# A change to a kernel

A Trainium2 kernel in raw Bass. Each change is traced through the code before it is run; then its result is given, and at the end why.

## The inputs

From the reference program:

~~~python
D_MODEL = 1024
BATCH = 1
SEQ = 256
DEPTH = 2
CONV_CH = D_MODEL // 2
CONV_WIDTH = 31
NSA_HEADS = 8
NSA_KV_HEADS = 2
HEAD_DIM = (D_MODEL // 2) // NSA_HEADS
CMP_BLOCK = 32
CMP_STRIDE = 16
CMP_HIDDEN = 256
SEL_BLOCK = 64
SEL_TOP_N = 16
WINDOW = 512
Q_BLOCK = 128
FORCE_SCORE = 1e4
SHORT_CONV_WIDTH = 3
MEM_LEN = 256
XA_HEADS = 4
XA_HEAD_DIM = D_MODEL // XA_HEADS
N_GROUPS = 4
EXPERTS_PER_GROUP = 8
N_EXPERTS = N_GROUPS * EXPERTS_PER_GROUP
EXPERT_HIDDEN = D_MODEL // 2
EXPERT_TOP_K = 2
DISPATCH_ROWS = 256
DN_ALPHA = (2 * DEPTH) ** 0.25
DN_BETA = (8 * DEPTH) ** -0.25
LN_EPS = 1e-5
NEG_INF = -1e30
KV_COLS = NSA_KV_HEADS * HEAD_DIM
EVEN_SPLIT_SIZES = (CONV_CH, CONV_CH, NSA_HEADS * HEAD_DIM, KV_COLS, KV_COLS, KV_COLS, KV_COLS, KV_COLS, KV_COLS, 3 * NSA_HEADS)
EVEN_IN_COLS = sum(EVEN_SPLIT_SIZES)
kernel_name = 'hybrid_conformer_nsa_shortconv_hmoe'
~~~

The reference program's inputs, by name, type and shape:

~~~text
x: float32 [1, 256, 1024]
mem: float32 [1, 256, 1024]
mem_wk: float32 [1024, 1024]
mem_wv: float32 [1024, 1024]
ev_w_in: float32 [1, 1024, 2328]
ev_conv_w: float32 [1, 31, 512]
ev_conv_b: float32 [1, 512]
ev_cnorm_g: float32 [1, 512]
ev_cnorm_b: float32 [1, 512]
ev_cmp_pe_k: float32 [1, 32, 64]
ev_cmp_w1_k: float32 [1, 2048, 256]
ev_cmp_w2_k: float32 [1, 256, 64]
ev_cmp_pe_v: float32 [1, 32, 64]
ev_cmp_w1_v: float32 [1, 2048, 256]
ev_cmp_w2_v: float32 [1, 256, 64]
ev_w_out: float32 [1, 1024, 1024]
od_w_in: float32 [1, 1024, 3072]
od_conv_w: float32 [1, 3, 1024]
od_w_out: float32 [1, 1024, 1024]
ln_mix_g: float32 [2, 1024]
ln_mix_b: float32 [2, 1024]
xa_wq: float32 [2, 1024, 1024]
xa_wo: float32 [2, 1024, 1024]
ln_xa_g: float32 [2, 1024]
ln_xa_b: float32 [2, 1024]
moe_wg: float32 [2, 1024, 4]
moe_bg: float32 [2, 4]
moe_we: float32 [2, 1024, 4, 8]
moe_be: float32 [2, 4, 8]
moe_w1: float32 [2, 32, 1024, 512]
moe_w3: float32 [2, 32, 1024, 512]
moe_w2: float32 [2, 32, 512, 1024]
ln_ffn_g: float32 [2, 1024]
ln_ffn_b: float32 [2, 1024]
~~~

## The kernel

This version passes the check below. Parts that the changes do not touch are left out, as marked.

~~~python
from contextlib import ExitStack
import concourse.bass as bass
from concourse import mybir
F32 = mybir.dt.float32
BF16 = mybir.dt.bfloat16
U32 = mybir.dt.uint32
I32 = mybir.dt.int32
ACT = mybir.ActivationFunctionType
ALU = mybir.AluOpType
AX = mybir.AxisListType.X
P = 128
D = 1024
S = 256
TT = S // P
KC = D // P
DEPTH = 2
# ... lines 17 to 21 left out
HD = (D // 2) // HEADS
CMP_STRIDE = 16
NCMP = (S - 32) // CMP_STRIDE + 1
XH = 4
# ... lines 26 to 35 stand in the diff
GELU_A = 0.044715
GELU_B = 0.7978845608028654
LN_COUNT = 3 * DEPTH
C_CB, C_CG, C_CN, C_OD, C_PK, C_PV, C_ALL = 0, 4, 8, 12, 36, 52, 68
class Steps:
    def __init__(self, eng, sem):
        self.eng, self.sem, self.n = eng, sem, 0
    def mark(self, ins):
        ins.then_inc(self.sem, 1)
        self.n += 1
        return self.n
    def wait(self, n=None):
        self.eng.wait_ge(self.sem, self.n if n is None else n)
    def do(self, ins):
        self.mark(ins)
        self.wait()
def program(nc, T, out):
    ctx = ExitStack()
    with ctx:
        def sb(name, shape, dt=F32):
            return ctx.enter_context(nc.sbuf_tensor(name, shape, dt))
        def sem(name):
            return ctx.enter_context(nc.semaphore(name))
        ring = sb("ring", [P, RING, 4096])
# ... lines 60 to 63 left out
        oT = sb("oT", [P, KC, S])
        mem_kT = sb("mem_kT", [P, KC, S])
        mem_v = sb("mem_v", [P, TT, D])
        gb = sb("gb", [P, 2, D])
# ... lines 68 to 74 stand in the diff
        probT = sb("probT", [P, 2, 2, TT, S])
        z = prob[:, 0:1, :, :].rearrange("p o a (b s) -> p (o a) b s", b=2)
        ghid, gtmp = probT[0:64, 0, 0, 0, :], probT[0:64, 0, 0, 1, :]
# ... lines 78 to 86 left out
        ident = sb("ident", [P, P])
# ... lines 88 to 95 left out
        zero16 = sb("zero16", [P, 512], BF16)
        half = sb("half", [P, TT])
        iota = sb("iota", [P, CAP])
        eps = sb("eps", [P, 1])
        round_caps = sb("round_caps", [P, ROUNDS - 1])
# ... lines 101 to 112 left out
        ohg = sb("ohg", [P, TT, NG])
        esel = sb("esel", [P, TT, 8])
        etmp = sb("etmp", [P, TT, NG, EPG])
# ... lines 116 to 126 stand in the diff
            for names, sizes in shapes:
                n = 1
                for x_ in sizes:
                    n *= x_
                v_ = flat[:, at:at + n]
                at += n
                if len(sizes) > 1:
# ... lines 134 to 148 stand in the diff
        mv = sb("mv", [P, TT, 2])
        rstd = sb("rstd", [P, TT, 1])
        esum = sb("esum", [P, TT, NG])
        vare = sb("vare", [P, TT, 1])
        banks = [ctx.enter_context(nc.psum_tensor(f"bank{i}", [P, 512], F32)) for i in range(8)]
        loaded = [sem(f"loaded{i}") for i in range(RING)]
# ... lines 155 to 197 left out
        rounds_ready = sem("rounds_ready")
        held_over = sem("held_over")
        shift_done = [sem(f"shift_done{L}") for L in range(DEPTH)]
        class Family:
            def __init__(self, name):
                self.w1_used = sem(f"{name}_w1_used")
                self.hid_done = sem(f"{name}_hid_done")
# ... lines 205 to 211 stand in the diff
                self.y_done = sem(f"{name}_y_done")
                self.y_ready = sem(f"{name}_y_ready")
                self.scattered = sem(f"{name}_scattered")
                self.disp_built = sem(f"{name}_disp_built")
                self.disp_gated = sem(f"{name}_disp_gated")
                self.gather_done = sem(f"{name}_gather_done")
                self.gathered = sem(f"{name}_gathered")
        main = Family("first")
        over = [Family(f"more{L}") for L in range(DEPTH)]
        slot_of, slot_uses, slot_last = {}, [0] * RING, [None] * RING
        order = []
        bank_of, fills, rotation = {}, [0] * 8, [0]
        moe_base = []
        def slot(key):
            return ring[:, slot_of[key][0], :]
        def wait_loaded(eng, key):
            s, n = slot_of[key]
            eng.wait_ge(loaded[s], 16 * n)
        def claim(pe, key, bank=None):
            b = rotation[0] if bank is None else bank
            if bank is None:
                rotation[0] = (b + 1) % 8
            if fills[b]:
                pe.wait_ge(bank_drained[b], fills[b])
            fills[b] += 1
            bank_of[key] = (b, fills[b])
            return banks[b]
        def filled(ins, key):
            ins.then_inc(bank_filled[bank_of[key][0]], 1)
        def wait_filled(eng, key):
            b, n = bank_of[key]
            eng.wait_ge(bank_filled[b], n)
            return banks[b]
        def drained(ins, key):
            ins.then_inc(bank_drained[bank_of[key][0]], 1)
# ... lines 247 to 256 stand in the diff
        def _(sp):
            at = [0]
            def load(key, dst_view, src):
                s = at[0] % RING
                at[0] += 1
                last = slot_last[s]
                if last is not None:
                    sp.wait_ge(last[0], last[1])
# ... lines 265 to 268 left out
                sp.dma_start(dst_view(ring[:, s, :]), src).then_inc(loaded[s], 16)
# ... lines 270 to 275 left out
            sp.dma_start(x[:, :, :], T["x"][0].rearrange("(t p) d -> p t d", p=P)).then_inc(x_loaded, 16)
            load_cols("av", T["ev_w_in"][0], 0)
            load_cols("ag", T["ev_w_in"][0], 512)
            sp.dma_start(rows1[0:TAPS * CC, :], T["ev_conv_w"][0].rearrange("j (c p) -> (j c) p", p=P)).then_inc(rows_loaded, 16)
            for c, n in ((C_CB, "ev_conv_b"), (C_CG, "ev_cnorm_g"), (C_CN, "ev_cnorm_b")):
                sp.dma_start(rows2[c:c + CC, :], T[n][0].rearrange("(c p) -> c p", p=P)).then_inc(rows_loaded, 16)
            sp.dma_start(rows2[C_OD:C_OD + 24, :], T["od_conv_w"][0].rearrange("j (c p) -> (j c) p", p=P)).then_inc(rows_loaded, 16)
            for c, n in ((C_PK, "ev_cmp_pe_k"), (C_PV, "ev_cmp_pe_v")):
                sp.dma_start(rows2[c:c + 16, :], T[n][0].rearrange("(j l) d -> j (l d)", l=2)).then_inc(rows_loaded, 16)
            sp.dma_start(gb[:, :, :], T["mem"][0].rearrange("(t p) d -> p t d", p=P)).then_inc(mem_loaded, 16)
# ... lines 286 to 289 left out
            load_cols("mk1", T["mem_wk"], 512)
            for b, n in enumerate(("ev_cmp_w1_k", "ev_cmp_w1_v")):
                load(f"c{b}", lambda r: r.rearrange("p (j n) -> p j n", j=16),
                     T[n][0].rearrange("(j p) n -> p j n", p=P))
            load_cols("mv0", T["mem_wv"], 0)
# ... lines 295 to 301 stand in the diff
                    load_out("wo_mix0a", T["ev_w_out"][0], 0)
                    load_out("wo_mix0b", T["ev_w_out"][0], 512)
                else:
                    for h in range(2):
                        for part, c0 in (("c", D), ("h", 2 * D), ("b", 0)):
                            load_cols(f"od_{part}{h}", T["od_w_in"][0], c0 + 512 * h)
                    load_out("wo_mix1a", T["od_w_out"][0], 0)
                    load_out("wo_mix1b", T["od_w_out"][0], 512)
                for h in range(2):
                    load_cols(f"xq{L}{h}", T["xa_wq"][L], 512 * h)
                for h in range(2):
                    load_out(f"xo{L}{'ab'[h]}", T["xa_wo"][L], 512 * h)
# ... lines 314 to 338 stand in the diff
                sp.dma_start(out[0, t * P:(t + 1) * P, :], x[:, t, :]).then_inc(stored, 16)
            sp.wait_ge(stored, 16 * TT)
        @block.tensor
        def _(pe):
            mm = nc.tensor.matmul
# ... lines 344 to 351 left out
            def transposed(key, src):
                for t in range(TT):
                    for h in range(2):
                        ps = claim(pe, (key, t, h))
                        if key[0] == "n" and h == 0:
                            if t == 1 or key[1] % 3 == 2:
                                keep_warm(ps, (20, 10)[t])
                            pe.wait_ge(n_ready, 2 * key[1] + t + 1)
# ... lines 360 to 363 left out
            def wait_xT(key):
                for t in range(TT):
                    for h in range(2):
                        wait_drained(pe, (key, t, h))
# ... lines 368 to 577 left out
            for L in range(DEPTH):
# ... lines 579 to 652 left out
                for t in range(TT):
                    for h in range(2):
                        wait_drained(pe, (("n", 3 * L + 1), t, h))
                    for k in range(KC):
# ... lines 657 to 666 stand in the diff
                ps = claim(pe, ("pos", L))
                keep_warm(ps, 15)
                pe.wait_ge(mask_ready, L + 1)
                mm(ps[:, 0:NE], tri[:, :], mask[:, 0, :], start=True, stop=True)
                mm(ps[:, NE:2 * NE], tri[:, :], mask[:, 1, :], start=True, stop=False)
                mm(ps[:, NE:2 * NE], ones[:, :], mask[:, 0, :], start=False, stop=True)
                mm(ps[:, 64:64 + NE], ones[:, :], mask[:, 0, :], start=True, stop=False)
                filled(mm(ps[:, 64:64 + NE], ones[:, :], mask[:, 1, :], start=False, stop=True), ("pos", L))
                pe.wait_ge(bank_drained[7], fills[7])
                keep_warm(banks[7], 6)
# ... lines 677 to 785 stand in the diff
            eng.wait_ge(gb_loaded, 32 * (i + 1))
            if i < LN_COUNT - 1:
                for h in range(2):
                    wait_filled(eng, (("n", i), t, h))
            else:
                eng.wait_ge(n_ready, 2 * i + t + 1)
            st.do(ops.tensor_tensor(x[:, t, :], x[:, t, :], gb[:, 0, :], ALU.mult))
            ops.tensor_tensor(x[:, t, :], x[:, t, :], gb[:, 1, :], ALU.add).then_inc(x_ready[t], 1)
        def norm_dve(st, v, i):
            if i == 0:
                v.wait_ge(small_loaded, 16 * 12)
            def stats(t):
# ... lines 798 to 809 stand in the diff
                v.wait_ge(ln_rstd, 2 * i + t + 1)
                nc.vector.tensor_scalar(x[:, t, :], x[:, t, :], mv[:, t, 0:1], rstd[:, t, :], ALU.subtract, ALU.mult).then_inc(n_ready, 1)
            def to_xT(t):
# ... lines 813 to 818 left out
                drained(nc.vector.tensor_tensor(o, o, lngT[:, i, 1, 4:8].unsqueeze(2).to_broadcast([P, 4, P]), ALU.add), (("n", i), t, 1))
# ... lines 820 to 832 left out
        def norm_act(a, i):
            for t in range(TT):
                ps = wait_filled(a, (("n", i), t, 0))
                for k in range(4):
                    ins = nc.scalar.activation(xT[:, k, t * P:(t + 1) * P], ps[:, k * P:(k + 1) * P], ACT.Identity,
                                               scale=lngT[:, i, 0, k:k + 1], bias=lngT[:, i, 1, k:k + 1])
                drained(ins, (("n", i), t, 0))
        @block.vector
        def _(v):
            st = Steps(v, dve_step)
            tt, ts, stt, cp = nc.vector.tensor_tensor, nc.vector.tensor_scalar, nc.vector.scalar_tensor_tensor, nc.vector.tensor_copy
            nc.vector.memset(zero16[:, :], 0.0).then_inc(zero_ready, 1)
# ... lines 845 to 852 stand in the diff
                for h in range(2):
                    if h:
                        ps = wait_filled(v, (("x",), t, h))
                        drained(cp(xT[:, 4 * h:4 * h + 4, t * P:(t + 1) * P], ps[:, :].rearrange("p (k s) -> p k s", k=4)), (("x",), t, h))
            ps = wait_filled(v, ("cols",))
            ts(cw[:, 0:TAPS * CC], ps[:, 0:TAPS * CC], 0.5, None, ALU.mult)
            drained(cp(cols[:, :], ps[:, P:P + C_ALL]), ("cols",))
            wait_drained(v, ("cols",))
            for c in range(CC):
                v.wait_ge(sig_ready, c + 1)
                ps = banks[bank_of[("a", c)][0]]
                drained(stt(out=aT[:, c, PAD:PAD + S], in0=scr[:, c % 2, :], scalar=1.0, in1=ps[:, 0:S], op0=ALU.add, op1=ALU.mult), ("a", c))
            for t in range(TT):
                ps = wait_filled(v, (("mem",), t, 1))
                drained(cp(memT[:, 4:8, t * P:(t + 1) * P], ps[:, :].rearrange("p (k s) -> p k s", k=4)), (("mem",), t, 1))
# ... lines 868 to 877 left out
            for k in range(TAPS):
                for c in range(CC):
                    w = cw[:, k * CC + c:k * CC + c + 1]
                    src = aT[:, c, k:k + S]
# ... lines 882 to 989 left out
            for L in range(DEPTH):
# ... lines 991 to 1037 left out
                cp(topf[:, :, 0, :], topi[:, :, 0, :]).then_inc(gexp_in, 1)
# ... lines 1039 to 1054 left out
                tt(rs[:, 2, :], top[:, :, 1, 1], top[:, :, 1, 0], ALU.subtract).then_inc(eexp_in, 1)
# ... lines 1056 to 1061 left out
                mk = mask[:, :, :].rearrange("p t (g e) -> p t g e", g=NG)
                for t in range(TT):
                    ins = tt(mk[:, t, :, :], ohg[:, t, :].unsqueeze(2).to_broadcast([P, NG, EPG]),
                             esel[:, t, :].unsqueeze(1).to_broadcast([P, NG, EPG]), ALU.mult)
# ... lines 1066 to 1093 stand in the diff
                st.do(tt(rs[:, 4, :], rs[:, 4, :], rs[:, 1, :], ALU.mult))
                st.do(nc.vector.reciprocal(rs[:, 4, :], rs[:, 4, :]))
                st.do(tt(rs[:, 5, :], rs[:, 4, :], rs[:, 3, :], ALU.mult))
# ... lines 1097 to 1099 left out
                v.wait_ge(mask_ready, L + 1)
                st.do(tt(esel[:, :, :], e01[:, 0, :, :], e01[:, 1, :, :], ALU.add))
                for t in range(TT):
# ... lines 1103 to 1165 stand in the diff
            st = Steps(a, act_step)
            act, cp = nc.scalar.activation, nc.scalar.copy
            for t in range(TT):
                ps = wait_filled(a, (("x",), t, 0))
                drained(cp(xT[:, 0:4, t * P:(t + 1) * P], ps[:, :].rearrange("p (k s) -> p k s", k=4)), (("x",), t, 0))
            for c in range(CC):
# ... lines 1172 to 1174 left out
                act(scr[:, c % 2, :], ps[:, S:2 * S], ACT.Tanh, scale=0.5).then_inc(sig_ready, 1)
            for t in range(TT):
                ps = wait_filled(a, (("mem",), t, 0))
                drained(cp(memT[:, 0:4, t * P:(t + 1) * P], ps[:, :].rearrange("p (k s) -> p k s", k=4)), (("mem",), t, 0))
            a.wait_ge(consts_ready, 2)
            cp(causal16[:, :], causal[:, :])
            cp(ident16[:, :], ident[:, :]).then_inc(masks16_ready, 1)
            for j in range(2):
                ps = wait_filled(a, ("q", j))
                drained(nc.scalar.mul(qT[:, 2 * j:2 * j + 2, :], ps[:, :].rearrange("p (c s) -> p c s", c=2), HD ** -0.5), ("q", j))
            ps = wait_filled(a, ("z",))
            zp = ps[:, :].rearrange("p (b s) -> p b s", b=2)
            for g in range(2):
                gg = slice(g * HD, (g + 1) * HD)
                cp(z[0:HD, :, g, :], zp[gg, :, :]).then_inc(z_ready, 1)
                cp(z[HD:P, :, g, 0:S - 1], zp[gg, :, 1:S]).then_inc(z_ready, 1)
            ps = wait_filled(a, ("k",))
            a.wait_ge(z_ready, 4)
            a.sem_inc(bank_drained[bank_of[("z",)][0]], 1)
# ... lines 1194 to 1196 left out
            drained(ins, ("k",))
# ... lines 1198 to 1252 left out
            for L in range(DEPTH):
                if L == 1:
                    for c in range(KC):
# ... lines 1256 to 1258 left out
                        cp(scr[:, c % 2, :], ps[:, 0:S]).then_inc(od_c, 1)
# ... lines 1260 to 1262 left out
                for j in range(4):
                    ps = wait_filled(a, ("xq", L, j))
                    drained(cp(qxT[:, 2 * j:2 * j + 2, :], ps[:, :].rearrange("p (c s) -> p c s", c=2)), ("xq", L, j))
                def xexps(h):
# ... lines 1267 to 1272 left out
                    drained(act(prob[:, h % 2, 1, 0:S], ps[:, S:2 * S], ACT.Exp, bias=stat[:, o + 1:o + 2], accum_out=stat[:, o + 3:o + 4]), ("xs", L, h))
                def evac_xo(h):
                    ps = wait_filled(a, ("xo", L, h))
                    drained(cp(oT[:, 2 * h:2 * h + 2, :], ps[:, :].rearrange("p (c s) -> p c s", c=2)), ("xo", L, h))
# ... lines 1277 to 1285 left out
                for t in range(TT):
                    ins = act(esum[:, t, :], g8[:, t, 0:NG], ACT.Exp, bias=rs[:, 0, t:t + 1], accum_out=rs[:, 1, t:t + 1])
                    if t == 0:
                        st.mark(ins)
                ins.then_inc(gexp, 1)
# ... lines 1291 to 1321 stand in the diff
        def _(g):
            st = Steps(g, pool_step)
            ms, sel = nc.gpsimd.memset, nc.gpsimd.affine_select
            st.do(ms(ident[:, :], 0.0))
# ... lines 1326 to 1328 left out
            def small(dst, src):
                g.dma_start(dst, src).then_inc(small_loaded, 16)
# ... lines 1331 to 1335 left out
            for m in range(2):
                for s, n in enumerate(("ln_mix", "ln_xa", "ln_ffn")):
                    dst = lngT[:, :, m, :].rearrange("p (l s) k -> p s l k", s=3)[:, s, :, :]
                    g.dma_start(dst, T[f"{n}_{'gb'[m]}"].rearrange("l (p k) -> p l k", k=KC)).then_inc(small_loaded, 16)
            g.dma_start(rbias[:, :, 0:NG], T["moe_bg"].unsqueeze(0).to_broadcast([P, DEPTH, NG])).then_inc(bias_loaded, 16)
            g.dma_start(rbias[:, :, NG:NG + NE], T["moe_be"].rearrange("l g e -> l (g e)").unsqueeze(0).to_broadcast([P, DEPTH, NE])).then_inc(bias_loaded, 16)
# ... lines 1342 to 1393 left out
~~~

## The check

Each version is built for the chip and then run in the instruction-level simulator with its race detector on. The run must end, and the outputs must be finite and agree with the reference within bounds. A version can fail by a data race, a semaphore race, a deadlock, NaN or inf, wrong values, a read of memory that it has not written, or a refusal by the build. The simulator fills memory that was never written with NaN and refuses most reads of bytes that still belong to an earlier tile. The race detector takes semaphore waits and drains, with what follows from them, as order. Queue order serves between TensorE's matmuls and transposes, except in the row-tile case below; on another engine it does not order a compute instruction's write after an earlier compute instruction's read, whatever the distance. It also counts as data races, when nothing orders them, two engines on one PSUM bank and 32-partition quadrant, reads included; two matmuls from different row tiles of one tiling mode into one bank and quadrant; and two Pool instructions in which different Q7 cores both read or both write the same 16 partitions, the cores being counted from each operand's start partition. A wait on an engine's compute instruction covers its earlier compute instructions. Most reads of SBUF or PSUM bytes last written under another tensor's name are refused, padding included.

## Change 1, to the kernel above

~~~diff
--- before.py
+++ after.py
@@ -26,10 +26,12 @@
 NG = 4
 EPG = 8
 NE = NG * EPG
-CAP = 64
-PAIRS = NE // 2
+CAP = 32
+Q = 4
 ROUNDS = S // CAP
 RING = 6
+SETS = RING // 3
+TURNS = NE // SETS
 ALPHA = (2 * DEPTH) ** 0.25
 EPS = 1e-5
 NEG = -1e30
@@ -68,7 +70,7 @@
         qT = sb("qT", [P, CC, S])
         aT = sb("aT", [P, CC, PAD + S])
         kT = sb("kT", [P, 2, 2 * S])
-        xgT = kT[:, :, :].rearrange("p a b -> p (a b)").rearrange("p (k s) -> p k s", k=KC)
+        xgT = kT[:, :, :].rearrange("p a b -> p (a b)")[:, 0:KC * CAP].rearrange("p (k s) -> p k s", k=KC)
         blocks = sb("blocks", [P, 2, 16, 2, 16])
         v_sb = sb("v_sb", [P, TT, 2, P])
         prob = sb("prob", [P, 2, 2, 2 * S])
@@ -116,11 +118,11 @@
         e01 = sb("e01", [P, 2, TT, EPG])
         rs = sb("rs", [P, 8, TT])
         mask = sb("mask", [P, TT, NE])
-        place = sb("place", [P, TT, NE + 2])
-        gate = sb("gate", [P, TT, NE + 2])
-        counts = sb("counts", [P, 4, PAIRS])
-        rounds = sb("rounds", [P, PAIRS, 2], I32)
-        shifted = sb("shifted", [P, TT, 2])
+        place = sb("place", [P, TT, NE])
+        gate = sb("gate", [P, TT, NE])
+        counts = sb("counts", [P, 4, NE])
+        rounds = sb("rounds", [P, NE, 2], I32)
+        shifted = sb("shifted", [P, TT, 1])
         def carve(t, shapes):
             flat = t[:].rearrange({3: "p a b -> p (a b)", 4: "p a b c -> p (a b c)", 5: "p a b c d -> p (a b c d)"}[len(t.shape)])
             at, found = 0, []
@@ -134,15 +136,15 @@
                     v_ = v_.rearrange(f"p ({names}) -> p {names}", **dict(zip(names.split(), sizes)))
                 found.append(v_)
             return found
-        hid, hidT, th, u512 = carve(probT, [("n", (512,)), ("c s", (4, P)), ("n", (512,)), ("n", (512,))])
+        hid, hidT, th, glu = carve(probT, [("n", (P,)), ("c s", (4, CAP)), ("n", (P,)), ("n", (P,))])
         y, comb, disp, dispg = carve(prob, [
-            ("n", (D,)),
+            ("n", (D // Q,)),
             ("n", (S,)),
-            ("t e s", (TT, 2, CAP)),
-            ("t e s", (TT, 2, CAP))])
-        more_disp, more_dispg = carve(blocks, [("t e s", (TT, 2, CAP)), ("t e s", (TT, 2, CAP))])
-        (more_xgT,) = carve(qT, [("k s", (KC, P))])
-        (more_y,) = carve(aT, [("n", (D,))])
+            ("t s", (TT, CAP)),
+            ("t q s", (TT, Q, CAP))])
+        more_disp, more_dispg = carve(blocks, [("t s", (TT, CAP)), ("t q s", (TT, Q, CAP))])
+        (more_xgT,) = carve(qT, [("k s", (KC, CAP))])
+        (more_y,) = carve(aT, [("n", (D // Q,))])
         more_comb = scr[:, 0, :]
         u = sb("u", [P, S])
         bn = sb("bn", [P, TT, 2, 6])
@@ -205,7 +207,6 @@
                 self.tanh_done = sem(f"{name}_tanh_done")
                 self.glu_done = sem(f"{name}_glu_done")
                 self.hidden_ready = sem(f"{name}_hidden_ready")
-                self.hidT_done = sem(f"{name}_hidT_done")
                 self.hidT_ready = sem(f"{name}_hidT_ready")
                 self.comb_done = sem(f"{name}_comb_done")
                 self.comb_ready = sem(f"{name}_comb_ready")
@@ -247,10 +248,10 @@
         def wait_drained(eng, key):
             b, n = bank_of[key]
             eng.wait_ge(bank_drained[b], n)
-        def load_rounds(eng, pair):
-            at_ = rounds[0:1, bass.ds(pair, 1), :] if not isinstance(pair, int) else rounds[0:1, pair:pair + 1, :]
+        def load_rounds(eng, e):
+            at_ = rounds[0:1, bass.ds(e, 1), :] if not isinstance(e, int) else rounds[0:1, e:e + 1, :]
             n = eng.value_load(at_[:, 0, 0:1], min_val=0, max_val=ROUNDS - 1)
-            before = eng.value_load(at_[:, 0, 1:2], min_val=0, max_val=8)
+            before = eng.value_load(at_[:, 0, 1:2], min_val=0, max_val=TT * S // CAP)
             return n, before
         block = ctx.enter_context(nc.Block())
         @block.sync
@@ -295,7 +296,7 @@
             load_cols("mv1", T["mem_wv"], 512)
             PARTS = (("moe_w1", "w1_used"), ("moe_w3", "hid_done"), ("moe_w2", "y_done"))
             def expert_weights(name, L, i, j):
-                w = T[name][L].rearrange("(i j) a b -> i j a b", j=2)[i, j]
+                w = T[name][L].rearrange("(i j) a b -> i j a b", j=SETS)[i, j]
                 return w.rearrange("(p k) n -> p (k n)", p=P)
             for L in range(DEPTH):
                 if L == 0:
@@ -314,25 +315,27 @@
                 for s in range(RING):
                     if slot_last[s] is not None:
                         sp.wait_ge(slot_last[s][0], slot_last[s][1])
-                    sp.dma_start(ring[:, s, :], expert_weights(PARTS[s // 2][0], L, 0, s % 2)).then_inc(loaded[s], 16)
+                    sp.dma_start(ring[:, s, :], expert_weights(PARTS[s % 3][0], L, 0, s // 3)).then_inc(loaded[s], 16)
                 moe_base.append(list(slot_uses))
                 sp.wait_ge(rounds_ready, L + 1)
-                with sp.Fori(1, PAIRS) as i:
-                    n, before = load_rounds(sp, i - 1)
-                    for s in range(RING):
-                        if s % 2 == 0:
+                e0 = L * NE
+                with sp.Fori(1, TURNS) as i:
+                    for j in range(SETS):
+                        n, before = load_rounds(sp, i * SETS + (j - SETS))
+                        for m in range(3):
                             with sp.If(n > 0):
-                                sp.wait_ge((over[L].w1_used, over[L].hid_done, over[L].y_done)[s // 2], before + n)
+                                sp.wait_ge((over[L].w1_used, over[L].hid_done, over[L].y_done)[m], before + n)
                                 sp.sem_inc(held_over, 1)
-                            sp.wait_ge((main.w1_used, main.hid_done, main.y_done)[s // 2], i + L * PAIRS)
-                        sp.dma_start(ring[:, s, :], expert_weights(PARTS[s // 2][0], L, i, s % 2)).then_inc(loaded[s], 16)
-                n, before = load_rounds(sp, PAIRS - 1)
-                with sp.If(n > 0):
-                    sp.wait_ge(over[L].scattered, before + n)
-                    sp.sem_inc(held_over, 1)
+                            sp.wait_ge((main.w1_used, main.hid_done, main.y_done)[m], i * SETS + (e0 + j - SETS + 1))
+                            sp.dma_start(ring[:, 3 * j + m, :], expert_weights(PARTS[m][0], L, i, j)).then_inc(loaded[3 * j + m], 16)
+                for j in range(SETS):
+                    n, before = load_rounds(sp, NE - SETS + j)
+                    with sp.If(n > 0):
+                        sp.wait_ge(over[L].scattered, before + n)
+                        sp.sem_inc(held_over, 1)
                 for s in range(RING):
-                    slot_uses[s] += PAIRS
-                    slot_last[s] = ((main.w1_used, main.hid_done, main.y_done)[s // 2], (L + 1) * PAIRS)
+                    slot_uses[s] += TURNS
+                    slot_last[s] = ((main.w1_used, main.hid_done, main.y_done)[s % 3], e0 + NE - SETS + s // 3 + 1)
                 at[0] = 0
             for t in reversed(range(TT)):
                 sp.wait_ge(x_ready[t], LN_COUNT)
@@ -657,10 +660,7 @@
                         ins = mm(ps[:, t * 64:t * 64 + NG + NE], xT[:, k, t * P:(t + 1) * P], wr[:, L, k, :],
                                  start=(k == 0), stop=(k == KC - 1))
                 filled(ins, ("lg", L))
-                acc = []
-                for t in range(TT):
-                    for h in range(2):
-                        acc.append(claim(pe, ("f", 3 * L + 2, t, h), bank=2 * t + h))
+                acc = [claim(pe, ("f", 3 * L + 2, q), bank=q) for q in range(Q)]
                 for a in acc:
                     mm(a[:, :], zero16[:, 0:P], zero16[:, :], start=True, stop=False, skip_group_check=True)
                 rotation[0] = 4
@@ -677,109 +677,95 @@
                 for b in range(4, 7):
                     pe.wait_ge(bank_drained[b], fills[b])
                 rotation[0] = 4
-                b1, b3 = banks[4:6]
-                bY = banks[6:8]
+                bX, b1, b3, bY = banks[4:8]
+                qs = [slice(q * CAP, (q + 1) * CAP) for q in range(Q)]
                 def gather(fam, d):
+                    for t in range(TT):
+                        for q in range(Q):
+                            w = D // Q
+                            ins = mm(bX[qs[q], 0:w], d[:, t, :], x[:, t, q * w:(q + 1) * w], start=(t == 0), stop=(t == TT - 1))
+                    ins.then_inc(fam.gather_done, 1)
+                def hidden(fam, m, slot_, xg):
+                    w = ring[:, slot_, :].rearrange("p (k n) -> p k n", k=KC)
                     for k in range(KC):
-                        for t in range(TT):
-                            src = x[:, t, :].rearrange("p (q k) -> p k q", k=KC)[:, k, :]
-                            ins = mm(bY[k // 4][:, (k % 4) * P:(k % 4 + 1) * P], src, d[:, t, :, :].rearrange("p e s -> p (e s)"),
-                                     start=(t == 0), stop=(t == TT - 1))
-                        if k % 4 == 3:
-                            ins.then_inc(fam.gather_done, 1)
-                def hidden(fam, m, xg):
-                    for k in range(KC):
-                        for j in range(2):
-                            w = ring[:, 2 * m + j, :].rearrange("p (k n) -> p k n", k=KC)
-                            ins = mm((b1, b3)[m][j * CAP:(j + 1) * CAP, :], xg[:, k, j * CAP:(j + 1) * CAP], w[:, k, :],
+                        for q in range(Q):
+                            ins = mm((b1, b3)[m][qs[q], 0:P], xg[:, k, :], w[:, k, q * P:(q + 1) * P],
                                      start=(k == 0), stop=(k == KC - 1))
                     ins.then_inc((fam.w1_used, fam.hid_done)[m], 1)
                 def turn(fam, dg):
+                    for t in range(TT):
+                        ins = nc.tensor.transpose(bY[:, S + t * P:S + (t + 1) * P], dg[:, t, :, :].rearrange("p q s -> p (q s)"), ident[:, :])
+                    ins.then_inc(fam.comb_done, 1)
+                def results(fam, slot_):
+                    w = ring[:, slot_, :].rearrange("p (c n) -> p c n", c=4)
+                    n = D // Q
                     for c in range(4):
-                        ins = nc.tensor.transpose(b1[:, c * P:(c + 1) * P], hid[:, :].rearrange("p (q c) -> p c q", c=4)[:, c, :], ident[:, :])
-                    ins.then_inc(fam.hidT_done, 1)
-                    for t in range(TT):
-                        ins = nc.tensor.transpose(b3[:, t * P:(t + 1) * P], dg[:, t, :, :].rearrange("p e s -> p (e s)"), ident[:, :])
-                    ins.then_inc(fam.comb_done, 1)
-                def results(fam):
-                    for c in range(4):
-                        for h in range(2):
-                            for j in range(2):
-                                w = ring[:, 4 + j, :].rearrange("p (c n) -> p c n", c=4)
-                                ins = mm(bY[h][j * CAP:(j + 1) * CAP, :], hidT[:, c, j * CAP:(j + 1) * CAP],
-                                         w[:, c, h * 512:(h + 1) * 512], start=(c == 0), stop=(c == 3))
+                        for q in range(Q):
+                            ins = mm(bY[qs[q], 0:n], hidT[:, c, :], w[:, c, q * n:(q + 1) * n], start=(c == 0), stop=(c == 3))
                     ins.then_inc(fam.y_done, 1)
                 def scatter(fam, cb, yy):
                     for t in range(TT):
-                        for h in range(2):
-                            ins = mm(acc[2 * t + h][:, :], cb[:, t * P:(t + 1) * P], yy[:, h * 512:(h + 1) * 512],
+                        for q in range(Q):
+                            n = D // Q
+                            ins = mm(acc[q][:, t * n:(t + 1) * n], cb[qs[q], t * P:(t + 1) * P], yy[qs[q], :],
                                      start=False, stop=False, skip_group_check=True)
                     ins.then_inc(fam.scattered, 1)
-                p0 = L * PAIRS
-                g0 = L * (PAIRS + 1)
+                e0 = L * NE
                 for t in range(TT):
                     pe.wait_ge(x_ready[t], 3 * L + 2)
-                pe.wait_ge(main.disp_built, p0 + 1)
+                pe.wait_ge(main.disp_built, e0 + 1)
                 gather(main, disp)
-                def pair(i, last):
-                    n1 = i + (L * PAIRS + 1)
-                    pe.wait_ge(main.gathered, i * 2 + 2 * (p0 + 1))
-                    for m in range(2):
-                        for j in range(2):
-                            s = 2 * m + j
-                            pe.wait_ge(loaded[s], (i + (moe_base[L][s] + 1)) * 16)
-                        if m == 1:
-                            pe.wait_ge(main.comb_ready, i + (g0 + 1))
-                        hidden(main, m, xgT)
-                    pe.wait_ge(main.y_ready, i + (g0 + 1))
+                def expert(i, j, last):
+                    e = i * SETS + j
+                    n1 = i * SETS + (e0 + j + 1)
+                    ready = [(i + (moe_base[L][3 * j + m] + 1)) * 16 for m in range(3)]
+                    pe.wait_ge(main.gathered, n1)
+                    pe.wait_ge(loaded[3 * j], ready[0])
+                    hidden(main, 0, 3 * j, xgT)
+                    pe.wait_ge(loaded[3 * j + 1], ready[1])
+                    hidden(main, 1, 3 * j + 1, xgT)
+                    pe.wait_ge(main.disp_gated, n1)
+                    turn(main, dispg)
                     if not last:
-                        pe.wait_ge(main.disp_built, i + (p0 + 2))
+                        pe.wait_ge(main.disp_built, n1 + 1)
                         gather(main, disp)
-                    pe.wait_ge(main.hidden_ready, n1)
-                    pe.wait_ge(main.disp_gated, i + (p0 + 1))
-                    turn(main, dispg)
+                    pe.wait_ge(loaded[3 * j + 2], ready[2])
+                    pe.wait_ge(main.comb_ready, n1)
+                    pe.wait_ge(main.hidT_ready, n1)
+                    results(main, 3 * j + 2)
+                    pe.wait_ge(main.y_ready, n1)
                     scatter(main, comb, y)
-                    for s in (4, 5):
-                        pe.wait_ge(loaded[s], (i + (moe_base[L][s] + 1)) * 16)
-                    pe.wait_ge(main.hidT_ready, n1)
-                    if not last:
-                        pe.wait_ge(main.gathered, i * 2 + 2 * (p0 + 2))
-                    results(main)
                     pe.wait_ge(rounds_ready, L + 1)
-                    n, before = load_rounds(pe, i)
-                    with pe.Fori(0, ROUNDS - 1) as q:
-                        with pe.If(n > q):
-                            fam = over[L]
-                            k1 = before + q + 1
-                            pe.wait_ge(main.y_ready, i + (g0 + 2))
-                            pe.wait_ge(main.comb_ready, i + (g0 + 2))
-                            pe.wait_ge(fam.disp_built, k1)
-                            gather(fam, more_disp)
-                            pe.wait_ge(fam.gathered, k1 * 2)
-                            hidden(fam, 0, more_xgT)
-                            hidden(fam, 1, more_xgT)
-                            pe.wait_ge(fam.hidden_ready, k1)
-                            pe.wait_ge(fam.disp_gated, k1)
-                            turn(fam, more_dispg)
-                            pe.wait_ge(fam.hidT_ready, k1)
-                            results(fam)
-                            pe.wait_ge(fam.y_ready, k1)
-                            pe.wait_ge(fam.comb_ready, k1)
-                            scatter(fam, more_comb, more_y)
-                with pe.Fori(0, PAIRS - 1) as i:
-                    pair(i, False)
-                pair(PAIRS - 1, True)
-                pe.wait_ge(main.y_ready, g0 + PAIRS + 1)
-                pe.wait_ge(main.comb_ready, g0 + PAIRS + 1)
-                for t in range(TT):
-                    for h in range(2):
-                        a = acc[2 * t + h][:, :]
-                        ins = mm(a, comb[:, t * P:(t + 1) * P], y[:, h * 512:(h + 1) * 512], start=False, stop=False,
-                                 skip_group_check=True)
-                        if t == TT - 1 and h == 1:
-                            ins.then_inc(main.scattered, 1)
-                        filled(mm(a, zero16[:, 0:P], zero16[:, :], start=False, stop=True, skip_group_check=True),
-                               ("f", 3 * L + 2, t, h))
+                    n, before = load_rounds(pe, e)
+                    with pe.If(n > 0):
+                        with pe.Fori(0, ROUNDS - 1) as r:
+                            with pe.If(n > r):
+                                fam = over[L]
+                                k1 = before + r + 1
+                                if not last:
+                                    pe.wait_ge(main.gathered, n1 + 1)
+                                pe.wait_ge(fam.disp_built, k1)
+                                gather(fam, more_disp)
+                                pe.wait_ge(fam.gathered, k1)
+                                hidden(fam, 0, 3 * j, more_xgT)
+                                hidden(fam, 1, 3 * j + 1, more_xgT)
+                                pe.wait_ge(fam.disp_gated, k1)
+                                turn(fam, more_dispg)
+                                pe.wait_ge(fam.comb_ready, k1)
+                                pe.wait_ge(fam.hidT_ready, k1)
+                                results(fam, 3 * j + 2)
+                                pe.wait_ge(fam.y_ready, k1)
+                                scatter(fam, more_comb, more_y)
+                            pe.nop()
+                        pe.nop()
+                with pe.Fori(0, TURNS - 1) as i:
+                    for j in range(SETS):
+                        expert(i, j, False)
+                for j in range(SETS):
+                    expert(TURNS - 1, j, j == SETS - 1)
+                for q in range(Q):
+                    filled(mm(acc[q][:, :], zero16[:, 0:P], zero16[:, :], start=False, stop=True, skip_group_check=True),
+                           ("f", 3 * L + 2, q))
                 if L + 1 < DEPTH:
                     transposed(("n", 3 * L + 2), x)
         def gain_bias(eng, ops, st, i, t):
@@ -798,12 +784,24 @@
                 if i:
                     v.wait_ge(x_ready[t], i)
                 for h in range(2):
-                    key = ("f", i, t, h)
-                    ps = wait_filled(v, key)
-                    xx = x[:, t, h * 512:(h + 1) * 512]
-                    drained(nc.vector.scalar_tensor_tensor(out=xx, in0=xx, scalar=ALPHA, in1=ps[:, :], op0=ALU.mult, op1=ALU.add), key)
-                    wait_drained(v, key)
-                    st.mark(nc.vector.bn_stats(out=bn[:, t, h, :], in_=xx))
+                    if i % 3 == 2:
+                        n = D // Q
+                        for q in (2 * h, 2 * h + 1):
+                            ps = wait_filled(v, ("f", i, q))
+                            xx = x[:, t, q * n:(q + 1) * n]
+                            ins = nc.vector.scalar_tensor_tensor(out=xx, in0=xx, scalar=ALPHA, in1=ps[:, t * n:(t + 1) * n], op0=ALU.mult, op1=ALU.add)
+                            if t == TT - 1:
+                                drained(ins, ("f", i, q))
+                                wait_drained(v, ("f", i, q))
+                            else:
+                                st.do(ins)
+                    else:
+                        key = ("f", i, t, h)
+                        ps = wait_filled(v, key)
+                        xx = x[:, t, h * 512:(h + 1) * 512]
+                        drained(nc.vector.scalar_tensor_tensor(out=xx, in0=xx, scalar=ALPHA, in1=ps[:, :], op0=ALU.mult, op1=ALU.add), key)
+                        wait_drained(v, key)
+                    st.mark(nc.vector.bn_stats(out=bn[:, t, h, :], in_=x[:, t, h * 512:(h + 1) * 512]))
                 st.wait()
                 nc.vector.bn_aggr(out=mv[:, t, :], in_=bn[:, t, :, :].rearrange("p a b -> p (a b)")).then_inc(ln_stats, 1)
             def plain(t):
@@ -845,8 +843,6 @@
             nc.vector.memset(aT[:, :, 0:PAD], 0.0)
             nc.vector.memset(blocks[:, :, :, :, :], 0.0)
             nc.vector.memset(g8[:, :, :], NEG)
-            nc.vector.memset(place[:, :, NE:NE + 2], -1.0)
-            nc.vector.memset(gate[:, :, NE:NE + 2], 0.0)
             st.do(nc.vector.memset(pc[:, :, :, :], 0.0))
             zeros_set = st.n
             for t in range(TT):
@@ -1066,28 +1062,29 @@
                     if t == 0:
                         st.mark(ins)
                 ins.then_inc(mask_ready, 1)
-                def place_of(t_, pair):
-                    return t_[:, :, bass.ds(pair * 2, 2)] if not isinstance(pair, int) else t_[:, :, 2 * pair:2 * pair + 2]
+                def place_of(t_, e):
+                    return t_[:, :, bass.ds(e, 1)] if not isinstance(e, int) else t_[:, :, e:e + 1]
                 def build(fam, d, places):
-                    return tt(d, iota[:, :].unsqueeze(1).unsqueeze(1).to_broadcast([P, TT, 2, CAP]),
-                              places.unsqueeze(3).to_broadcast([P, TT, 2, CAP]), ALU.is_equal).then_inc(fam.disp_built, 1)
-                def weight(fam, d, dg, pair):
-                    tt(dg, d, place_of(gate, pair).unsqueeze(3).to_broadcast([P, TT, 2, CAP]), ALU.mult).then_inc(fam.disp_gated, 1)
-                def take(fam, xg, h):
-                    cp(xg[:, 4 * h:4 * h + 4, :], banks[6 + h][:, :].rearrange("p (k s) -> p k s", k=4)).then_inc(fam.gathered, 1)
+                    return tt(d, iota[:, :].unsqueeze(1).to_broadcast([P, TT, CAP]),
+                              places.to_broadcast([P, TT, CAP]), ALU.is_equal).then_inc(fam.disp_built, 1)
+                def weight(fam, d, dg, e):
+                    tt(dg, d.unsqueeze(2).to_broadcast([P, TT, Q, CAP]),
+                       place_of(gate, e).unsqueeze(3).to_broadcast([P, TT, Q, CAP]), ALU.mult).then_inc(fam.disp_gated, 1)
+                def take(fam, xg):
+                    nc.vector.transpose(xg, banks[4][:, 0:S].rearrange("p (q k) -> p k q", k=KC)).then_inc(fam.gathered, 1)
                 def silu_in(fam):
-                    stt(out=u512, in0=th, scalar=1.0, in1=banks[4][:, :], op0=ALU.add, op1=ALU.mult).then_inc(fam.glu_done, 1)
+                    stt(out=glu, in0=th, scalar=1.0, in1=banks[5][:, 0:P], op0=ALU.add, op1=ALU.mult).then_inc(fam.glu_done, 1)
                 def glu_out(fam):
-                    stt(out=hid, in0=u512, scalar=0.5, in1=banks[5][:, :], op0=ALU.mult, op1=ALU.mult).then_inc(fam.hidden_ready, 1)
-                nc.vector.memset(comb, 0.0).then_inc(main.comb_ready, 1)
-                nc.vector.memset(y, 0.0).then_inc(main.y_ready, 1)
+                    stt(out=hid, in0=glu, scalar=0.5, in1=banks[6][:, 0:P], op0=ALU.mult, op1=ALU.mult).then_inc(fam.hidden_ready, 1)
+                def turn(fam):
+                    nc.vector.transpose(hidT, hid.rearrange("p (q c) -> p c q", c=4)).then_inc(fam.hidT_ready, 1)
                 ps = wait_filled(v, ("pos", L))
                 pv = ps[:, 0:2 * NE].rearrange("p (t e) -> p t e", t=TT)
                 st.do(stt(out=place[:, :, 0:NE], in0=pv, scalar=1.0, in1=mask[:, :, :], op0=ALU.add, op1=ALU.mult))
                 st.do(ts(place[:, :, 0:NE], place[:, :, 0:NE], -1.0, None, ALU.add))
-                p0 = L * PAIRS
+                e0 = L * NE
                 build(main, disp, place_of(place, 0))
-                drained(nc.vector.tensor_reduce(counts[:, 0, :], ps[:, 64:64 + NE].rearrange("p (i j) -> p i j", j=2), AX, ALU.max), ("pos", L))
+                drained(cp(counts[:, 0, :], ps[:, 64:64 + NE]), ("pos", L))
                 v.wait_ge(gexp, L + 1)
                 v.wait_ge(eexp, L + 1)
                 st.do(ts(rs[:, 4, :], rs[:, 3, :], 1.0, None, ALU.add))
@@ -1103,63 +1100,71 @@
                     st.mark(tt(gate[:, t, 0:NE].rearrange("p (g e) -> p g e", g=NG), ohg[:, t, :].unsqueeze(2).to_broadcast([P, NG, EPG]),
                                esel[:, t, :].unsqueeze(1).to_broadcast([P, NG, EPG]), ALU.mult))
                 st.wait()
-                v.wait_ge(main.disp_built, p0 + 1)
+                v.wait_ge(main.disp_built, e0 + 1)
                 weight(main, disp, dispg, 0)
-                for h in range(2):
-                    v.wait_ge(main.gather_done, 2 * p0 + h + 1)
-                    take(main, xgT, h)
+                v.wait_ge(main.gather_done, e0 + 1)
+                take(main, xgT)
+                v.wait_ge(main.disp_gated, e0 + 1)
+                build(main, disp, place_of(place, 1))
                 wait_drained(v, ("pos", L))
                 st.do(ts(counts[:, 1, :], counts[:, 0, :], float(CAP), None, ALU.is_gt))
-                for r_ in (2, 3):
+                for r_ in range(2, ROUNDS):
                     st.do(stt(out=counts[:, 1, :], in0=counts[:, 0, :], scalar=float(r_ * CAP), in1=counts[:, 1, :], op0=ALU.is_gt, op1=ALU.add))
                 st.do(nc.vector.tensor_copy(rounds[:, :, 0], counts[:, 1, :]))
                 a_, b_ = 1, 2
-                for step in (1, 2, 4, 8):
+                for step in (1, 2, 4, 8, 16):
                     st.mark(cp(counts[:, b_, 0:step], counts[:, a_, 0:step]))
-                    st.do(tt(counts[:, b_, step:PAIRS], counts[:, a_, step:PAIRS], counts[:, a_, 0:PAIRS - step], ALU.add))
+                    st.do(tt(counts[:, b_, step:NE], counts[:, a_, step:NE], counts[:, a_, 0:NE - step], ALU.add))
                     a_, b_ = b_, (3 if a_ == 1 else a_)
                 st.mark(nc.vector.memset(rounds[:, 0, 1:2], 0))
-                cp(rounds[:, 1:PAIRS, 1], counts[:, a_, 0:PAIRS - 1]).then_inc(rounds_ready, 1)
+                cp(rounds[:, 1:NE, 1], counts[:, a_, 0:NE - 1]).then_inc(rounds_ready, 1)
                 v.wait_ge(rounds_ready, L + 1)
-                def pair(i, last):
-                    n1 = i + (L * PAIRS + 1)
-                    if not last:
-                        v.wait_ge(main.disp_gated, i + (p0 + 1))
-                        v.wait_ge(main.gather_done, i * 2 + 2 * (p0 + 1))
-                        build(main, disp, place_of(place, i + 1))
+                def expert(i, j, left):
+                    e = i * SETS + j
+                    n1 = i * SETS + (e0 + j + 1)
                     v.wait_ge(main.tanh_done, n1)
                     silu_in(main)
                     v.wait_ge(main.glu_done, n1)
+                    v.wait_ge(main.hid_done, n1)
                     glu_out(main)
-                    if not last:
-                        for h in range(2):
-                            v.wait_ge(main.gather_done, i * 2 + (2 * (p0 + 1) + h + 1))
-                            take(main, xgT, h)
+                    v.wait_ge(main.hidden_ready, n1)
+                    turn(main)
+                    if left > 0:
+                        v.wait_ge(main.gather_done, n1 + 1)
+                        take(main, xgT)
                         v.wait_ge(main.comb_done, n1)
-                        v.wait_ge(main.disp_built, i + (p0 + 2))
-                        weight(main, disp, dispg, i + 1)
-                    n, before = load_rounds(v, i)
-                    with v.Fori(0, ROUNDS - 1) as q:
-                        with v.If(n > q):
-                            fam = over[L]
-                            k1 = before + q + 1
-                            v.wait_ge(main.y_done, n1)
-                            ts(shifted[:, :, :], place_of(place, i), round_caps[:, bass.ds(q, 1)], None, ALU.subtract).then_inc(shift_done[L], 1)
-                            v.wait_ge(shift_done[L], k1)
-                            build(fam, more_disp, shifted[:, :, :])
-                            for h in range(2):
-                                v.wait_ge(fam.gather_done, k1 * 2 - 1 + h)
-                                take(fam, more_xgT, h)
-                            v.wait_ge(fam.disp_built, k1)
-                            weight(fam, more_disp, more_dispg, i)
-                            v.wait_ge(fam.disp_gated, k1)
-                            v.wait_ge(fam.tanh_done, k1)
-                            silu_in(fam)
-                            v.wait_ge(fam.glu_done, k1)
-                            glu_out(fam)
-                with v.Fori(0, PAIRS - 1) as i:
-                    pair(i, False)
-                pair(PAIRS - 1, True)
+                        v.wait_ge(main.disp_built, n1 + 1)
+                        weight(main, disp, dispg, e + 1)
+                    if left > 1:
+                        v.wait_ge(main.disp_gated, n1 + 1)
+                        build(main, disp, place_of(place, e + 2))
+                    n, before = load_rounds(v, e)
+                    with v.If(n > 0):
+                        with v.Fori(0, ROUNDS - 1) as r:
+                            with v.If(n > r):
+                                fam = over[L]
+                                k1 = before + r + 1
+                                ts(shifted[:, :, :], place_of(place, e), round_caps[:, bass.ds(r, 1)], None, ALU.subtract).then_inc(shift_done[L], 1)
+                                v.wait_ge(shift_done[L], k1)
+                                build(fam, more_disp, shifted[:, :, :])
+                                v.wait_ge(fam.disp_built, k1)
+                                weight(fam, more_disp, more_dispg, e)
+                                v.wait_ge(fam.gather_done, k1)
+                                take(fam, more_xgT)
+                                v.wait_ge(fam.tanh_done, k1)
+                                silu_in(fam)
+                                v.wait_ge(fam.glu_done, k1)
+                                v.wait_ge(fam.hid_done, k1)
+                                glu_out(fam)
+                                v.wait_ge(fam.hidden_ready, k1)
+                                turn(fam)
+                            v.nop()
+                        v.nop()
+                with v.Fori(0, TURNS - 1) as i:
+                    for j in range(SETS):
+                        expert(i, j, 2)
+                for j in range(SETS):
+                    expert(TURNS - 1, j, SETS - 1 - j)
                 norm_dve(st, v, 3 * L + 2)
         @block.scalar
         def _(a):
@@ -1291,31 +1296,29 @@
                 a.wait_ge(eexp_in, L + 1)
                 act(rs[:, 3, :], rs[:, 2, :], ACT.Exp).then_inc(eexp, 1)
                 def first_half(fam, n1):
-                    a.wait_ge(fam.hid_done, n1)
-                    act(th, banks[4][:, :], ACT.Tanh, scale=0.5).then_inc(fam.tanh_done, 1)
-                def second_half(fam, n1, cb, yy, last=None):
-                    a.wait_ge(fam.hidT_done, n1)
-                    cp(hidT[:, :, :], banks[4][:, :].rearrange("p (c s) -> p c s", c=4)).then_inc(fam.hidT_ready, 1)
+                    a.wait_ge(fam.w1_used, n1)
+                    act(th, banks[5][:, 0:P], ACT.Tanh, scale=0.5).then_inc(fam.tanh_done, 1)
+                def second_half(fam, n1, cb, yy):
                     a.wait_ge(fam.comb_done, n1)
-                    if last is not None:
-                        a.wait_ge(fam.scattered, last)
-                    cp(cb, banks[5][:, 0:S]).then_inc(fam.comb_ready, 1)
+                    cp(cb, banks[7][:, S:2 * S]).then_inc(fam.comb_ready, 1)
                     a.wait_ge(fam.y_done, n1)
-                    for h in range(2):
-                        ins = cp(yy[:, h * 512:(h + 1) * 512], banks[6 + h][:, :])
-                    ins.then_inc(fam.y_ready, 1)
-                g0 = L * (PAIRS + 1)
-                with a.Fori(0, PAIRS) as i:
-                    n1 = i + (L * PAIRS + 1)
-                    first_half(main, n1)
-                    second_half(main, n1, comb, y, i + (g0 + 1))
-                    a.wait_ge(rounds_ready, L + 1)
-                    n, before = load_rounds(a, i)
-                    with a.Fori(0, ROUNDS - 1) as q:
-                        with a.If(n > q):
-                            k1 = before + q + 1
-                            first_half(over[L], k1)
-                            second_half(over[L], k1, more_comb, more_y)
+                    cp(yy, banks[7][:, 0:D // Q]).then_inc(fam.y_ready, 1)
+                e0 = L * NE
+                with a.Fori(0, TURNS) as i:
+                    for j in range(SETS):
+                        n1 = i * SETS + (e0 + j + 1)
+                        first_half(main, n1)
+                        second_half(main, n1, comb, y)
+                        a.wait_ge(rounds_ready, L + 1)
+                        n, before = load_rounds(a, i * SETS + j)
+                        with a.If(n > 0):
+                            with a.Fori(0, ROUNDS - 1) as r:
+                                with a.If(n > r):
+                                    k1 = before + r + 1
+                                    first_half(over[L], k1)
+                                    second_half(over[L], k1, more_comb, more_y)
+                                a.nop()
+                            a.nop()
                 if L + 1 < DEPTH:
                     norm_act(a, 3 * L + 2)
         @block.gpsimd
~~~

### Trace

1. The hunks in order.
   - Constants: CAP 64→32, Q=4, ROUNDS=8, SETS=2, TURNS=16; one expert at a time instead of a pair.
   - xgT becomes 256 columns of kT; place, gate, counts and rounds are indexed by expert.
   - The carves of probT, prob, blocks, qT and aT shrink. `hidT_done` goes.
   - `load_rounds` takes an expert, bound 16.
   - SP: slot 3j+m holds part m of set j.
   - PE: `acc` is bank q with columns (t, n). bX, b1, b3, bY are banks 4–7. gather, hidden, turn, results and scatter are rewritten, and so is the overflow loop.
   - norm_dve reads (f, i, q). The pad memsets and the initial y and comb memsets go.
   - DVE: `take` and `turn` use the 32×32 transpose; the build/weight order changes.
   - ACT: tanh waits on `w1_used`; comb and y come from bank 7.

2. Space and carves. prob holds 2·2·512=2048 columns; y 256 + comb 256 + disp 64 + dispg 256 = 832. probT needs 512 of 2048, blocks 320 of 1024, qT 256 of 1024 and aT 256. All fit.

3. Is the layout arithmetic right? `gather` puts x[:, q*256:(q+1)*256] in partitions 32q+s of bank 4. The view "p (q k) -> p k q" with k=8 picks column 8q'+k. The Trainium skill's page on VectorE says its transpose works on independent 32×32 blocks, so xgT[32q+q', k, s] holds feature 256q+8q'+k = 8p+k. That matches "(p k) n" in the weights. For hid, column 4q'+c of quadrant q is hidden unit 128q+4q'+c = 4p+c, matching "(p c)". `results` leaves features 256q.. in quadrant q, and `scatter` puts them in bank q. norm_dve adds `ps[:, t*n:(t+1)*n]` to `x[:, t, q*n:(q+1)*n]`. Consistent.

4. Do the column and row tiles break accumulation? The four groups in bank 4 sit in four different quadrants, and the Trainium skill's PSUM page calls groups in different quadrants of one bank independent. `scatter` uses K=32 at rows 32q, so four row tiles, but row tile q writes only `acc[q]`, bank q. No bank sees two row tiles of that mode. The zeroing matmul is full-array, a different mode. Accumulation flags stay start=False after one start=True.

5. First trip of the main path, L=0. DVE builds expert 0 (disp_built 1), weights it (disp_gated 1), takes on gather_done 1, then builds expert 1 after `disp_gated, e0 + 1`; the gather's read of disp is covered by the gather_done wait. PE at expert 0 waits gathered 1, runs hidden twice, turn, then needs disp_built 2, which is already issued, and gathers expert 1. DVE needs tanh_done 1 (from w1_used 1) and hid_done 1, so it reaches hidT_ready 1, then takes on gather_done 2. No cycle.

6. Middle trip, expert 10: n1=11. DVE takes after `gather_done, n1 + 1` = 12, weights after `comb_done, n1` = 11 and builds e+2=12. Last: expert 30 has left=1, weights 31 and builds nothing; expert 31 has left=0. The loop's largest e is 29, so e+2=31, inside place. disp_built totals 1+1+30=32, disp_gated 1+31=32, gathers 1+31=32; layer 1 starts from e0=32 correctly.

7. Bank sharing. Bank 5: ACT tanh, then DVE after tanh_done; PE writes it next after `hidT_ready, n1`. Bank 6: PE writes again after the same wait; DVE read it after hid_done. Bank 7: ACT reads comb, PE runs results only after `comb_ready, n1`; ACT reads y, PE turns again only after `y_ready, n1`. Bank 4: next gather follows `gathered, n1`. No two engines meet.

8. Main SBUF reuse. th, glu and hid are rewritten after tanh_done n1+1, which follows PE's hidT_ready n1 wait. hidT is rewritten after hid_done n1+1, later than results n1 on PE, and the check lets that wait cover earlier PE work. xgT is rewritten after gather_done n1+1, later than hidden n1. comb and y are rewritten after comb_done and y_done of the next expert, later than scatter.

9. Weights. Slot 3j+m at i=1, j=0 waits for `main.w1_used` ≥ 2+e0−1 = e0+1, expert 0's use; j=1 waits e0+2. `n, before` at i*SETS+(j−SETS) names the same expert, so overflow uses are awaited too. ready = 16(i+base+1), and slot_uses grows by 16 per layer, one load per turn. slot_last for s=5 is e0+32. Correct.

10. Scan. Five doublings 1..16 cover 32 entries; rows go 1→2→3→2→3→2, and no row is read and written by one step. `before` is at most 512/32=16. rounds is at most 7, and `round_caps` has 7 columns; the lines filling it are left out.

11. Removed memsets: y and comb were read by the delayed scatter; now scatter reads them only after this expert's comb_ready and y_ready. The place padding is no longer indexed. Closed.

12. Overflow rounds. Does anything order `weight(fam, more_disp, more_dispg, e)` of round r+1 after PE's `turn(fam, more_dispg)` of round r? DVE in round r waits disp_built, gather_done, tanh_done, glu_done, hid_done and hidden_ready. PE's turn comes after hid_done. DVE's next waits are shift_done and disp_built k1+1, both its own. The old order waited gather_done before weight, and gather of the next round lies behind turn on PE; the new order puts weight first. So more_dispg is rewritten with no wait on comb_done k1: an unordered write after read.

13. When does step 12 execute? It needs two rounds of one expert, so a count above 64 of 256 tokens. With n=1 it never runs, and a later expert's main path (tanh_done) covers the previous turn. Mean load is 512/32=16 per expert. The router inputs and weights are not printed, so a count above 64 cannot be shown.

14. Other overflow buffers: more_disp is rewritten after gather_done k1 and hidden_ready k1; shifted after disp_built k1; more_xgT after gather_done k1+1; bank 4 after `main.gathered, n1 + 1`. Ordered.

15. norm_dve: the drain is signalled only for t=1; t=0 uses `st.do`, and both feed bn_stats after waits. The call order of stats is left out; ascending t matches.

16. Weighing: the main path, layout and counts close. The one fault, step 12, is met only with a load over 64 on one expert, four times the mean. The riskiest access on the ordinary path is the bank 7 sharing, closed by `pe.wait_ge(main.comb_ready, n1)`. A pass is expected, with a data race on more_dispg as the leading alternative.

Verdict before the run: it passes the check (chance of passing: 64 in 100).

### Result

The version failed with a data race.

~~~text
RaceCondition: Single-core race (core 0)
WRITE(blocks) without proper synchronization with prior op READ(blocks) which is PE instruction #5331, but this WRITE is only synchronized with PE instructions through #5330.
Prior Instruction I-3846 :  PE Matmult wait:S[more1_disp_gated]>=R[PE_tmp_3769] out=[dt.float32@bank7_set+256:[[512, 128], [1, 128]]] in=[dt.float32@ident_set:[[128, 128], [1, 128]], dt.float32@blocks_set+64:[[1024, 128], [1, 128]]] start_tensor_calc=True stop_tensor_calc=True is_transpose=True tile_size=(128, 128) tile_position=(0, 0) 
Current Instruction I-5998 : DVE TensorTensor wait:S[more1_disp_built]>=R[DVE_tmp_5993] out=[dt.float32@blocks_set+64:[[1024, 128], [1, 256]]] in=[dt.float32@blocks_set:[[1024, 128], [32, 2], [0, 4], [1, 32]], dt.float32@gate_set:R[DVE_tmp_5836][[64, 128], [32, 2], [0, 4], [0, 32]]] op=AluOpType.mult  update:S[more1_disp_gated]++1
~~~

## Trying a fix

Step 12 found this fault: I-5998 is `weight` writing `more_dispg` at blocks+64, I-3846 (PE #5331) is `turn`'s first transpose, and #5330 is what `hid_done` covers. Moving `weight` behind `gather_done` supplies that order; step 13's doubt about two rounds is answered by `more1`.

~~~diff
--- before.py
+++ after.py
@@ -1149,6 +1149,6 @@
                                 build(fam, more_disp, shifted[:, :, :])
                                 v.wait_ge(fam.disp_built, k1)
+                                v.wait_ge(fam.gather_done, k1)
                                 weight(fam, more_disp, more_dispg, e)
-                                v.wait_ge(fam.gather_done, k1)
                                 take(fam, more_xgT)
                                 v.wait_ge(fam.tanh_done, k1)
~~~

The gather of a round follows the previous round's `turn` on PE, so its `gather_done` covers both transposes. PE's gather needs only `disp_built`, so no cycle arises. `weight` still precedes `hidden_ready`, which protects `more_disp` from the next `build`. No space or count changes. The remaining risk is a later fault in layer 1, or wrong values, that the race kept from showing; the other overflow buffers recount as ordered. Chance of passing: 85 in 100.

The patched version passed the check.

The run confirms that ordering `weight` behind the new round's gather clears the check; the version was not run on a chip. It is a cure: the order is real, and `weight` can no longer overlap that gather. A wait on `fam.comb_done` for k1 at the round's end would do too. Two statements need correcting. `more1` shows an overflow round of layer 1, not two rounds of one expert. Two rounds follow from the missing order: had a later expert's main path stood between, its `tanh_done` wait would have covered #5331. "needs only `disp_built`" misses `pe.wait_ge(main.gathered, n1 + 1)`, already raised by an earlier `take`.

## Why change 1 failed

The check takes semaphore waits, with what follows from them, as order, so a write on DVE needs a wait that reaches the earlier PE read, also across two trips of a loop. Before the change the wait `k1 * 2 - 1 + h` on `gather_done` stood ahead of `weight` and carried that order from trip to trip.

The Trainium skill's architecture overview calls unsynchronised access to one memory by independent engines a real hazard. Corruption on a chip is possible; not run.

The trace in hindsight. Step 12 reached the fault exactly. What step 13 states is true; step 16 went wrong by weighing the fault away on it: "The router inputs and weights are not printed, so a count above 64 cannot be shown." It set a mean load of 16 against the threshold and silently treated even routing as likely.

The mean is right (512/32), but it bounds nothing. `mask` multiplies a group choice `ohg` by an expert choice `esel`, and no printed line balances the load. The code is built for the case: `with v.Fori(0, ROUNDS - 1) as r:` permits seven overflow rounds. CAP fell from 64 to 32, so a load of 65 to 128, which formerly took one overflow round, now takes two or three. That should have lowered the chance of a pass in step 16, since the fault shows once any expert executes two rounds.

Step 8 misnames one wait: ACT rewrites `th` after `w1_used` n1+1, not after `tanh_done` n1+1, which that write itself raises. The order it claims still holds, since PE's `hidden` of the next expert follows its `hidT_ready` n1 wait. Of the deciding steps, 7 on the banks and 10 on the doubling rows hold, and the patched version passed without touching what they cover.

To carry over. When a reorder in a loop body moves a buffer write ahead of a cross-engine wait, check whether that wait was what ordered the write after the previous trip's read. If it was, and no other wait gives that order, do not discount the race on an assumed average load where the loop provides for more trips.
